# A change to a kernel

A Trainium2 kernel in raw Bass. Each change is traced through the code before it is run; then its result is given, and at the end why.

## The inputs

From the reference program:

~~~python
D_MODEL = 1024
BATCH = 1
SEQ = 512
DEPTH = 1
GRID_W = 64
CTX_LEN = 256
NA_HEADS = 8
NA_HEAD_DIM = 64
NA_WIDTH = NA_HEADS * NA_HEAD_DIM
NA_KH = 8
NA_KW = 16
NA_QB_W = 16
NA_KB_W = NA_QB_W + NA_KW
NA_NCB = GRID_W // NA_QB_W
HG_HEADS = 4
HG_DK = 128
HG_WIDTH = HG_HEADS * HG_DK
HG_CHUNK = 64
MIX_WIDTH = NA_WIDTH + HG_WIDTH
IN_COLS = 3 * NA_WIDTH + 5 * HG_WIDTH
PEER_HEADS = 8
PEER_NKEYS = 128
PEER_EXPERTS = PEER_NKEYS * PEER_NKEYS
PEER_TOPK = 16
PEER_DQ = 256
PEER_BLOCK = 128
N_MOD = 6
EPS = 1e-6
DEPTH_2 = 2
BLOCK = 128
RET_HEADS = 4
RET_DIM = 128
SB_HEADS = 8
SB_DIM = 64
DIFF_HEADS = 8
DIFF_DIM = 64
REL_BUCKETS = 32
REL_MAX_DIST = 128
D_FF = 2816
CONV_W = 3
ALPHA = (2 * DEPTH_2) ** 0.25
BETA = (8 * DEPTH_2) ** -0.25
LN_EPS = 1e-5
ROPE_BASE = 10000.0
RET_W = RET_HEADS * RET_DIM
SB_W = SB_HEADS * SB_DIM
EVEN_IN = 4 * RET_W + 3 * SB_W
EVEN_SPLITS = [RET_W, 2 * RET_W, 3 * RET_W, 4 * RET_W, 4 * RET_W + SB_W, 4 * RET_W + 2 * SB_W]
def setup_inputs(seed=0):
    out = dict(first_inputs(seed))
    for name, value in second_inputs(seed + 1).items():
        if name != "x":
            out[name + "_2"] = value
    return out
def setup_inputs(seed=0):
    import zlib
    import numpy as np
    out = dict(_drawn_inputs(seed))
    spreads = {}
    factors = {'b_mod': 4.555,
     'norm1': 4.495,
     'norm2': 13.128,
     'na_rpb': 8.0,
     'hg_lb': 4.556,
     'hg_norm': 5.717,
     'lam_q1_2': 8.0,
     'lam_k1_2': 8.0,
     'lam_q2_2': 42.44,
     'lam_k2_2': 33.528,
     'subln_g_2': 27.516,
     'conv_b_2': 6.339}
    for name, (base, spread) in spreads.items():
        noise = np.random.default_rng([zlib.crc32(name.encode()), seed]).standard_normal(out[name].shape)
        drawn = base * np.exp(spread * noise) if base else spread * noise
        out[name] = jnp.asarray(drawn.astype(out[name].dtype))
    for name, factor in factors.items():
        out[name] = (out[name] * factor).astype(out[name].dtype)
    return out
~~~

## The kernel

This version passes the check below. Parts that the changes do not touch are left out, as marked.

~~~python
from contextlib import ExitStack
import concourse.bass as bass
import numpy as np
from concourse import mybir
F32 = mybir.dt.float32
F32R = mybir.dt.float32r
U32 = mybir.dt.uint32
U8 = mybir.dt.uint8
ALU = mybir.AluOpType
ACT = mybir.ActivationFunctionType
AX = mybir.AxisListType
P = 128
D = 1024
KT = D // P
S = 512
C = 256
GRID_W, ROWS = 64, 8
NA_HEADS, NA_KH, NA_KW, QB, KB = 8, 8, 16, 16, 32
NCB = GRID_W // QB
# ... lines 20 to 23 left out
PEER_HEADS, NKEYS, TOPK = 8, 128, 16
SLOTS = PEER_HEADS * TOPK
TT = S // P
RET_HEADS, SB_HEADS, DIFF_HEADS = 4, 8, 8
D_FF = 2816
FT = D_FF // P
# ... lines 30 to 34 left out
LN_MIN = 2.0 ** -63
LN_EXP, SILU = "natural_log_exp_and_others", "silu_and_others"
# ... lines 37 to 46 stand in the diff
            ("up0", 2 * FT), ("down0", FT),
            ("dq", 8), ("dk", 8), ("dv", 8), ("out_o", 8), ("up1", 2 * FT), ("down1", FT)]
FIRST, NCHUNK = {}, 0
for _name, _n in SECTIONS:
    FIRST[_name] = NCHUNK
    NCHUNK += _n
COPIES_AFTER, _n = {}, 0
for _c in range(FIRST["q"], FIRST["rq"]):
    if _c < FIRST["q"] + 3:
        _more = 0
# ... lines 57 to 66 stand in the diff
SPLIT_FROM, _n = {}, 0
for _name, _tiles in [("h1", KT), ("hc", KT), ("mix1", KT), ("h2", KT), ("x2", KT), ("mix2", KT), ("x3", KT), ("x4", KT),
                      ("mix3", KT), ("x5", KT)]:
    SPLIT_FROM[_name] = _n
    _n += _tiles
NORM_FROM = {name: KT * j for j, name in enumerate(("h1", "hc", "h2", "x2", "x3", "x4", "x5", "out"))}
# ... lines 73 to 77 left out
for _name, _n in PARAMS:
    PCOL[_name] = (NPAR, _n)
    NPAR += _n
def build(nc, t):
    ctx = ExitStack()
    place = {}
    with ctx:
# ... lines 85 to 93 left out
        def sem(name):
            return ctx.enter_context(nc.semaphore(name))
        RING = sb("RING", [P, NSLOT, BLK * P])
        RHI = sb("RHI", [P, NSLOT, BLK * P], F32R)
        XL, XC = sb("XL", [P, KT, S]), sb("XC", [P, KT, C])
        HL, HC = sb("HL", [P, KT, S]), sb("HC", [P, KT, C])
        AR = sb("AR", [P, 30720])
        PAR = sb("PAR", [P, NPAR])
        IDN, ONES = sb("IDN", [P, P]), sb("ONES", [P, P])
        IDN_R = sb("IDN_R", [P, P], F32R)
        MOD = sb("MOD", [P, 48, 2])
# ... lines 105 to 108 left out
        RLO, HL_R, HC_R, XC_R = (over(n, F32R) for n in ("RING", "HL", "HC", "XC"))
        RHI_F = over("RHI", F32)
        PS = ctx.enter_context(nc.psum_tensor("PS", [P, 8 * 512], F32))
        PEER_UV = nc.dram_tensor("peer_uv", (NKEYS * NKEYS, 2 * D), F32, kind="Internal").ap()
        def bank(b, a=0, n=512):
            return PS[:, b * 512 + a:b * 512 + a + n]
        def ar(a, n):
            return AR[:, a:a + n]
# ... lines 117 to 121 left out
        chunk_used = sem("chunk_used")
# ... lines 123 to 133 left out
        class Steps:
            def __init__(self, eng, s):
                self.eng, self.s, self.n = eng, s, 0
            def done(self, ins):
                ins.then_inc(self.s, 1)
                self.n += 1
# ... lines 140 to 166 left out
        H1S, HCS, H2S = (over_mix, HL_R), (XC_R, HC_R), (parts_at(8192), parts_at(12288))
        MIXS, X2S, X4S = (parts_at(8192), over_mix), (over_mix, HL_R), (parts_at(16384), parts_at(20480))
        XFS = (parts_at(22528), parts_at(26624))
        FACTS = (parts_at(0, FT), parts_at(FT * S, FT))
# ... lines 171 to 175 left out
        FULL = ar(FT * S, FT * S).rearrange("p (a b) -> p a b", a=FT)
# ... lines 177 to 192 left out
        HLF, HCF, XCF = (x[:].rearrange("p k s -> p (k s)") for x in (HL, HC, XC))
# ... lines 194 to 203 left out
        NA_STEPS = NA_HEADS // 2 * NCB
# ... lines 205 to 212 left out
        HT = ar(0, 4096).rearrange("p (a b) -> p a b", a=TT)
        KEYS = ar(4096, 2048).rearrange("p (a b) -> p a b", a=16)
        Q2 = ar(6144, 2048).rearrange("p (a b) -> p a b", a=4)
        SCALL = ar(16384, 2048 * TT).rearrange("p (t a b) -> p t a b", t=TT, a=16)
        SC = [SCALL[:, j] for j in range(TT)]
        SC2 = ar(24576, 2048).rearrange("p (a b) -> p a b", a=16)
        V16 = ar(26624, 256).rearrange("p (a b) -> p a b", a=16)
        I16 = ar(26880, 256).bitcast(U32).rearrange("p (a b) -> p a b", a=16)
        I16F = ar(27136, 256)
        TOP = ar(27392, 128).rearrange("p (a b) -> p a b", a=8)
        POS, POSH, POSL = (ar(27520 + 128 * j, 128).bitcast(U32) for j in range(3))
        POSHF, POSLF, SEL1, SEL2, EXPV = (ar(27904 + 128 * j, 128) for j in range(5))
        SUMV = ar(28544, 8)
        IDX = XCF[:, 0:512].bitcast(U32)
# ... lines 227 to 235 stand in the diff
        DECAY = four(19456)
        PAST, NPAST, NTRI, NONE = (ar(21504 + 128 * j, 128) for j in range(4))
        SDEC = NP_
        RO = EW[:, 0:2048].rearrange("p (a b) -> p a b", a=4)
        RSQ = HLF[:, 0:2048].rearrange("p (a b) -> p a b", a=4)
        RST = HLF[:, 2048:4096].rearrange("p (a b) -> p a b", a=4)
        SBL, SBP = [HLF[:, 0:SBW], EW[:, 0:SBW]], [HLF[:, SBW:2 * SBW], EW[:, SBW:2 * SBW]]
        SBA = [HLF[:, 2 * SBW:3 * SBW], ar(14336, SBW), ar(14336 + SBW, SBW)]
# ... lines 244 to 246 left out
        DQL, DKL = over("AR", F32R, [P, KT, S], 0), over("AR", F32R, [P, KT, S], 4096)
        DK, STRIP = eight(4096), eight(12288)
        DQH = over("AR", F32R, [P, KT, S], 24576)
        DKH = [over("AR", F32R, [P, S], 28672 + S * h)[:] for h in range(4)] + [
# ... lines 251 to 258 left out
        DNM, DRS, DRI = SMALL[:, 0:64], SMALL[:, 64:128], SMALL[:, 128:192]
# ... lines 260 to 283 left out
        ho = {k: sem(f"ho_{k}") for k in ("o", "sq", "sum", "root")}
        wq_evac, ht_full, ht_evac = sem("wq_evacuated"), sem("ht_full"), sem("ht_evacuated")
# ... lines 286 to 291 stand in the diff
        tile_added = sem("tile_added")
        strip_split = sem("strips_split")
# ... lines 294 to 297 left out
        up_sems = {k: sem(f"up_{k}") for k in ("c", "half", "evac", "sg", "full", "high", "act", "down")}
        up = [{"use": l, **up_sems} for l in range(2)]
        df = {k: sem(f"df_{k}") for k in ("lam", "lams", "lame", "late", "s", "max", "exp", "w", "t", "wt", "av", "o",
                                          "squares", "root", "scaled", "scaled_last", "turned")}
        dv_evac = sem("dv_evacuated")
# ... lines 303 to 308 stand in the diff
            sp.dma_start(PAR[:], t["par"]).then_inc(par_in, 16)
            sp.dma_start(XL[:], t["xl"]).then_inc(s_in, 16)
            sp.dma_start(XC[:], t["xc"]).then_inc(s_in, 16)
            sp.dma_start(IDN[:], t["ident"]).then_inc(s_in, 16)
            sp.dma_start(ONES[:], t["ones"]).then_inc(s_in, 16)
            for c in range(FIRST["rq"]):
                if c >= NSLOT:
                    sp.wait_ge(chunk_used, c - NSLOT + 1)
# ... lines 317 to 319 left out
            with sp.Fori(FIRST["rq"] // NSLOT, NCHUNK // NSLOT) as g:
                for j in range(NSLOT):
                    sp.wait_ge(chunk_used, g * NSLOT + (j - NSLOT + 1))
                    sp.dma_start(RING[:, j, :], t["wstream"][g * NSLOT + j]).then_inc(w_landed[j], 16)
            sp.wait_ge(phase, 4 * 17)
            sp.dma_start(t["out"], XL[:]).then_inc(s_out, 16)
            sp.wait_ge(s_out, 16)
# ... lines 327 to 332 stand in the diff
            pool.dma_start(XCF, t["level_masks"]).then_inc(s_hm, 16)
            pool.wait_ge(s_bt, 16)
            for i in range(2 * NA_STEPS):
                pair, b = divmod(i // 2, NCB)
                h = 2 * pair + i % 2
                off = QB * b - KC0[b]
# ... lines 339 to 345 stand in the diff
            pool.wait_ge(s_hm, 16)
            pool.tensor_copy(HM, XCF).then_inc(masks_ready, 1)
            pool.memset(MROWS[2], 0.0).then_inc(phase, 1)
            pool.wait_ge(phase, 4 * 3)
            for d in range(2):
# ... lines 351 to 353 left out
                for y in range(14):
                    m, half = 1 << (y // 2), y % 2
# ... lines 356 to 359 left out
                    lo, hi = slice(0, m), slice(m, 2 * m)
# ... lines 361 to 367 left out
                for n, b in enumerate(HG_BLOCKS):
                    if n in (2, 4):
                        after(pool, s, "qk", 13 if n == 2 else 14, 14)
                    u = slice(4 * b, 4 * b + 4)
# ... lines 372 to 393 stand in the diff
            barrier(pool, 9)
            pool.wait_ge(proj[1], 8)
            pool.wait_ge(s_even, 64)
            rotary(pool, steps, RK, RKR, HCF)
            barrier(pool, 10)
            for src, turned in ((SBQ, SBQ_TURNED), (SBK, SBK_TURNED)):
                for r, to in zip(HALVES, HALVES[::-1]):
                    pool.dma_start(turned[to], src[r]).then_inc(sb_turned, 16)
# ... lines 402 to 405 left out
            for h in range(DBY_POOL):
                pool.wait_ge(df["root"], h + 1)
                for ib in range(TT):
                    o = DO[:, h, P * ib:P * ib + P]
                    ins = pool.tensor_scalar(o, o, DROOT[:, TT * h + ib:TT * h + ib + 1], None, ALU.mult)
                ins.then_inc(df["scaled"], 1)
# ... lines 412 to 414 left out
        def _(pe):
            def split(name, k):
                pe.wait_ge(x_split, SPLIT_FROM[name] + k + 1)
            def parts(c, k):
# ... lines 419 to 425 stand in the diff
                for k in range(KT if together else 0):
                    if lead is not None:
                        lead(k)
                    split(name, k)
                    for i in range(together):
                        mm = three_passes(to(i), parts(c + i, k), tile(xs, k), pe, k == 0, k == KT - 1)
# ... lines 432 to 438 stand in the diff
                    if b >= 3:
                        if isinstance(free, dict):
                            after(pe, free, "res", b - 2, KT)
                        else:
                            pe.wait_ge(free, b - 2)
                    for k in range(KT):
                        mm = three_passes(to(b), parts(c + i, k), tile(xs, k), pe, k == 0, k == KT - 1)
                    if xs2 is not None:
                        for k in range(KT):
# ... lines 448 to 457 stand in the diff
                    pe.wait_ge(free, base)
                for j in range(4):
                    pe.wait_ge(w_split, nth_split(c + j) + 1)
                    for i, (xs, cols) in enumerate(stationary):
# ... lines 462 to 465 left out
                    mm.then_inc(chunk_used, 1)
# ... lines 467 to 488 left out
            def modulation(c, which, b):
# ... lines 490 to 495 left out
                mm.then_inc(chunk_used, len(which))
# ... lines 497 to 501 left out
            main, side = (lambda i: bank(i % 3)), (lambda i: bank(3 + i % 3, 0, C))
# ... lines 503 to 521 left out
            free = proj[0]
# ... lines 523 to 526 left out
                b = tiles(FIRST[name], 4, H1S, "h1", main, free, b, HCS, side)
            b = tiles(FIRST["hq"], 4, H1S, "h1", main, free, b)
            pe.wait_ge(free, b - 4)
            for i in range(10):
                pe.wait_ge(free, b - 2)
# ... lines 532 to 537 left out
                b = tiles(FIRST[name], 4, H1S, "h1", main, free, b, HCS, side)
            b = token_tiles(FIRST["i"], [(H1S, token_columns(n)) for n in range(4)]
                            + [(HCS, token_columns(n)) for n in range(2)], 0, free, b)
            pe.wait_ge(free, b)
# ... lines 542 to 591 left out
            for d in range(2):
# ... lines 593 to 595 left out
                for x in range(16):
                    half = x % 2
# ... lines 598 to 647 left out
            def turn_tokens(i):
                tt, half = divmod(i, 2)
                if i >= 3:
                    pe.wait_ge(ht_evac, i - 2)
                for j in range(4):
# ... lines 653 to 660 stand in the diff
                if q >= 2:
                    pe.wait_ge(pk_sc, q - 1)
                for tt in range(TT):
# ... lines 664 to 681 stand in the diff
            passing(pe, 9)
            keep_clock(5, 13)
            free = proj[1]
            b = 0
            for name in ("rq", "rk", "rg", "sq", "sk"):
                b = tiles(FIRST[name], 4, X2S, "x2", main, free, b)
# ... lines 688 to 702 left out
            def rt_values(t):
                pair, j = divmod(t, TT)
                for y in range(2):
# ... lines 706 to 709 left out
                    pe.matmul(bank(3 + y, P * j, S - P * j), RV[:, j, P * h:P * h + P],
                              SDEC[(2 * t + y) % 4][:, 0:S - P * j], start=(j == 0), stop=(j == TT - 1),
                              skip_group_check=True).then_inc(rt["av"], 1)
# ... lines 713 to 745 left out
            def sb_weights(h):
# ... lines 747 to 750 left out
                def add(bb, at, n, lhs, a):
                    for x in SBS[h % 2]:
                        mm = pe.matmul(bank(b + bb, at, n), lhs, x[:, a:a + n], start=False, stop=True,
                                       skip_group_check=True)
                    return mm
                pe.matmul(bank(b, 0, 512), IDN_R[:], npast.unsqueeze(1).to_broadcast([P, 4, P]), start=False, stop=True,
                          skip_group_check=True)
# ... lines 758 to 794 left out
            def ffn(l):
# ... lines 796 to 810 left out
                c, follow = FIRST[f"down{l}"], mean(ln[2 * l + 1])
# ... lines 812 to 838 left out
            free = proj[2]
# ... lines 840 to 918 left out
        def _(act):
            steps = Steps(act, act_step)
            def chunk(c):
                act.wait_ge(chunk_used, c + 1)
# ... lines 923 to 934 left out
            def scale(s, gain, shift, to):
# ... lines 936 to 962 left out
            for k in range(KT):
                act.wait_ge(ctx_scaled, k + 1)
                act.activation(HC[:, k, :], HC[:, k, :], ACT.Identity, scale=A1[:, k, 1:2],
                               bias=MOD[:, k, 1:2]).then_inc(norm_out, 1)
            barrier(act, 1)
            free = proj[0]
            b = 0
            def done(ins):
                ins.then_inc(free, 1)
            for i in range(4):
                chunk(FIRST["q"] + i)
                done(act.activation(QT[:, i, :].rearrange("p (b r c) -> p r b c", b=NCB, r=ROWS),
                                    bank(b % 3).rearrange("p (r b c) -> p r b c", r=ROWS, b=NCB), ACT.Copy,
                                    scale=0.125))
# ... lines 977 to 1015 left out
            for t in range(NA_STEPS + 2):
                if t >= 2:
                    for x in range(2):
# ... lines 1019 to 1021 left out
                        act.activation(NPT[x], bank(4 + x), ACT.Copy).then_inc(na["pt"], 1)
# ... lines 1023 to 1031 left out
            for d in range(2):
# ... lines 1033 to 1044 left out
                for n in range(6 + 2):
# ... lines 1046 to 1049 left out
                    if n >= 2:
                        b = HG_BLOCKS[n - 2]
                        after(act, s, "kt", n - 1, 6)
                        act.activation(Z[d][:, 512 * b:512 * b + 512], bank(b), ACT.Copy).then_inc(s["kz"], 1)
# ... lines 1054 to 1056 left out
            for h in range(HG_HEADS):
                act.wait_ge(ho["o"], h + 1)
                act.activation(HLF[:, 512 * h:512 * h + 512], bank(h), ACT.Copy)
                act.activation(HLF[:, 2048 + 512 * h:2560 + 512 * h], bank(h), ACT.Square).then_inc(ho["sq"], 1)
# ... lines 1061 to 1063 left out
            evacuate_rows(1, FIRST["mod2"], 6)
            evacuate_rows(2, FIRST["mod2"] + 16, 7)
# ... lines 1066 to 1111 stand in the diff
            free = proj[1]
            b = 0
            for name, dst, func, by in (("rq", RQ, ACT.Copy, 1.0), ("rk", RK, ACT.Copy, 1.0), ("rg", RG, ACT.Silu, 1.0),
                                        ("sq", SBQ, ACT.Copy, 0.125), ("sk", SBK, ACT.Copy, 1.0)):
                for i in range(4):
                    chunk(FIRST[name] + i)
                    act.activation(dst[:, i, :], bank(b % 3), func, scale=by).then_inc(free, 1)
                    b += 1
            for name, dst, first in (("rv", RV, 4), ("sv", SV, 0)):
                chunk(FIRST[name] + 3)
                for i in range(TT):
                    act.activation(dst[:, i, :], bank(first + i), ACT.Copy).then_inc(free, 1)
            barrier(act, 10)
            act.preload_act_table_set(LN_EXP)
            for h in range(RET_HEADS):
                act.wait_ge(rt["av"], 2 * TT * (h // 2) + 2 * TT - 1 + h % 2)
                act.activation(RO[:, h, :], bank(3 + h % 2), ACT.Copy).then_inc(rt["o"], 1)
# ... lines 1129 to 1161 left out
            def ffn(l):
                u, cw, cb = up[l], PCOL["conv_w"][0] + 3 * 2 * FT * l, PCOL["conv_b"][0] + 2 * FT * l
                c0 = FIRST[f"up{l}"]
                def pair(g, j):
                    for x in (2 * j, 2 * j + 1):
                        act.wait_ge(chunk_used, g * BLK + (c0 + x + 1))
                        if x == 2 * j:
                            act.wait_ge(u["act"], g * 4 + (FT * l + j + 1))
                        act.activation(HL[:, x, :], bank(x % 4), ACT.Identity,
                                       scale=PAR[:, bass.ds(g * BLK + (cw + 2 * 2 * FT + x), 1)],
# ... lines 1172 to 1185 left out
            free = proj[2]
            b = 0
            for x in range(2):
                chunk(FIRST["dv"] + 4 * x + 3)
                for i in range(TT):
                    act.activation(DV[:, i, 512 * x:512 * x + 512], bank(4 - 4 * x + i), ACT.Copy).then_inc(dv_evac, 1)
# ... lines 1192 to 1198 left out
            for i in range(n_df + 4):
# ... lines 1200 to 1208 left out
                if 2 <= i < n_df + 2:
# ... lines 1210 to 1214 left out
                    act.activation(DWT[k % 2][:, 0:n], bank(4 + k % 2, 0, n), ACT.Copy).then_inc(df["wt"], 1)
                if i >= 4:
                    k = i - 4
                    act.wait_ge(df["av"], k + 1)
                    act.activation(DO[:, k // TT, P * (k % TT):P * (k % TT) + P], bank(6 + k % 2, 0, P), ACT.Copy,
                                   scale=DRI[:, 2 * k:2 * k + 1]).then_inc(df["o"], 1)
# ... lines 1221 to 1229 left out
        def _(dve):
            steps = Steps(dve, dve_step)
            def split_chunk(c, g=0, per=0):
                hi, lo, x = (r[:, c % NSLOT, :] for r in (RHI, RLO, RING))
                n = nth_split(c)
                dve.wait_ge(w_landed[c % NSLOT], g * (16 * per // NSLOT) + 16 * (c // NSLOT + 1))
                dve.tensor_copy(hi, x).then_inc(w_high, 1)
                dve.wait_ge(w_high, g * per + (n + 1))
                dve.tensor_tensor(lo, x, hi.bitcast(F32), ALU.subtract).then_inc(w_split, 1)
            ahead = NSLOT - 1
# ... lines 1240 to 1338 left out
            for d in range(2):
# ... lines 1340 to 1356 left out
                for y in range(14):
                    m, a = 1 << (y // 2), 1024 * (y % 2)
                    view = lambda x: x[:, a:a + 1024].rearrange("p (n m) -> p n m", m=2 * m)
                    lo, hi = slice(0, m), slice(m, 2 * m)
# ... lines 1361 to 1401 left out
            for k in range(KT):
                if k + ahead < KT:
                    split_chunk(FIRST["out"] + k + ahead)
                dve.wait_ge(chunk_used, FIRST["out"] + k + 1)
                dve.scalar_tensor_tensor(XL[:, k, :], bank(k % 3), MOD[:, 16 + k, 0:1], XL[:, k, :], ALU.mult,
                                         ALU.add).then_inc(n2["res"], 1)
            first_chunks("wq")
            normed(n2, "h2", HL, H2S)
            barrier(dve, 7)
# ... lines 1411 to 1423 stand in the diff
                    steps.done(dve.max(V16[:, q, 0:8], sc[:, q, :]))
                    between(q % 2)
# ... lines 1426 to 1447 stand in the diff
                vv = V16.rearrange("p (h x) k -> p h x k", x=2)[:, h0:h1]
                grid = [P, h1 - h0, TOPK, TOPK]
                steps.done(dve.tensor_tensor(cand[:, h0:h1].rearrange("p h (a b) -> p h a b", a=TOPK),
# ... lines 1451 to 1453 left out
                pos = POS.rearrange("p (h k) -> p h k", h=PEER_HEADS)
                for h in heads:
                    steps.done(dve.max(TOP[:, h, 0:8], cand[:, h, :]))
                    between(h % 2)
# ... lines 1458 to 1476 stand in the diff
                steps.wait()
                steps.done(dve.tensor_copy(POSHF[:, cols], POSH[:, cols]))
# ... lines 1479 to 1481 left out
                keys = I16F.rearrange("p (h x a) -> p h x a", x=2, a=TOPK)[:, h0:h1]
                for e, rank in ((eq, POSHF), (eq2, POSLF)):
# ... lines 1484 to 1492 left out
                for e, sel in ((eq, SEL1), (eq2, SEL2)):
# ... lines 1494 to 1496 left out
                one = slice(SLOTS * tt + lo, SLOTS * tt + hi)
# ... lines 1498 to 1503 stand in the diff
                steps.wait()
                steps.done(dve.reciprocal(total, total))
                steps.wait()
                dve.tensor_tensor(GATE[:, one].rearrange("p (h k) -> p h k", k=TOPK), by_head(EXPV),
# ... lines 1508 to 1526 stand in the diff
                if k == KT - 1:
# ... lines 1528 to 1537 stand in the diff
            add_tile(TT - 1, lambda k, ins: ins.then_inc(nf["res"], 1))
# ... lines 1539 to 1541 left out
            chunks("rq", ahead)
# ... lines 1543 to 1601 left out
            def mix_out(name, s, *norm):
                c = FIRST[name]
                residual(s, c, KT, ahead, lambda k: k, lambda k: dve.wait_ge(chunk_used, c + k + 1), *norm)
            def ffn(l, *norm):
                u, cw, c0 = up[l], PCOL["conv_w"][0] + 3 * 2 * FT * l, FIRST[f"up{l}"]
                def pair(g, j):
                    for x in (2 * j, 2 * j + 1):
                        split_chunk(c0 + x + ahead, g, BLK)
                        dve.wait_ge(u["c"], g * BLK + (2 * FT * l + x + 1))
                        dve.scalar_tensor_tensor(HL[:, x, 1:S], bank(x % 4, 0, S - 1),
                                                 PAR[:, bass.ds(g * BLK + (cw + 2 * FT + x), 1)], HL[:, x, 1:S],
                                                 ALU.mult, ALU.add).then_inc(u["half"], 1)
                        dve.wait_ge(u["half"], g * BLK + (2 * FT * l + x + 1))
# ... lines 1615 to 1618 left out
                    hi, lo, x = (f[:, bass.ds(g * 4 + j, 1), :].rearrange("p a s -> p (a s)") for f in FACTS + (FULL,))
                    dve.tensor_tensor(x, HL[:, 2 * j, :], HL[:, 2 * j + 1, :], ALU.mult).then_inc(u["full"], 1)
                    dve.wait_ge(u["full"], g * 4 + (FT * l + j + 1))
                    dve.tensor_copy(hi, x).then_inc(u["high"], 1)
                    dve.wait_ge(u["high"], g * 4 + (FT * l + j + 1))
                    dve.tensor_tensor(lo, x, hi.bitcast(F32), ALU.subtract).then_inc(u["act"], 1)
# ... lines 1625 to 1629 left out
                def ready(k):
                    last = FT * k + FT - 1
                    if last % BLK == BLK - 1:
                        dve.wait_ge(chunk_used, FIRST[f"down{l}"] + last // BLK + 1)
                    else:
                        tiles = [(FT * n + FT - 1) % BLK != BLK - 1 for n in range(KT)]
# ... lines 1636 to 1644 left out
            for c in range(16):
# ... lines 1646 to 1650 left out
                else:
                    hi, lo = (DKH[h], DKL[:, h, :]) if c >= 8 else (DQH[:, h, :], DQL[:, h, :])
# ... lines 1653 to 1694 left out
                    split_tile(DK[:, h, :], DKH[h], DKL[:, h, :], df["late"])
# ... lines 1696 to 1820 left out
~~~

## The check

Each version is built for the chip and then run in the instruction-level simulator with its race detector on. The run must end, and the outputs must be finite and agree with the reference within bounds. A version can fail by a data race, a semaphore race, a deadlock, NaN or inf, wrong values, a read of memory that it has not written, or a refusal by the build. The simulator fills memory that was never written with NaN and refuses most reads of bytes that still belong to an earlier tile.

## Change 1, to the kernel above

~~~diff
--- before.py
+++ after.py
@@ -37,10 +37,12 @@
 BLK = 8
 NSLOT = 4
 NROW = 8
-PARTS = [(0, 0, SLOTS // 2), (0, SLOTS // 2, SLOTS)] + [(j, 0, SLOTS) for j in range(1, TT)]
-EXP_AT = [24, 88] + [SLOTS * j + 56 for j in range(1, TT - 1)]
+PARTS = [(0, 16 * a, 16 * b) for a, b in ((0, 1), (1, 2), (2, 4), (4, 8))] + [(j, 0, SLOTS) for j in range(1, TT)]
+EXP_AT = [0, 0, 18, 36, 94, 184, 312]
+EARLY, EARLY_IN_WQ, EARLY_FROM = 24, 18, 6
 COPY_ROWS = 256
 COPIES = 2 * NKEYS * NKEYS // COPY_ROWS
+POOL_COPIES = NA_HEADS // 2 * NCB + 12
 SECTIONS = [("mod1", 16), ("q", 4), ("k", 4), ("v", 4), ("hq", 4), ("zf", 4), ("zb", 4), ("i", 4), ("g", 4),
             ("mod2", 24), ("mod3", 8), ("out", 8), ("wq", 16),
             ("rq", 4), ("rk", 4), ("rg", 4), ("sq", 4), ("sk", 4), ("rv", 4), ("sv", 4), ("out_e", 8),
@@ -57,10 +59,10 @@
     elif _c < FIRST["mod2"]:
         _more = 2 if _c % 2 == 0 or _c % 3 == 0 else 1
     else:
-        _more = 2 if _c % 4 == 0 and _c < FIRST["out"] else 1
+        _more = 2 if _c % 4 == 0 and _c < FIRST["out"] else int(_c < FIRST["wq"] + 4)
     COPIES_AFTER[_c] = range(_n, _n + _more)
     _n += _more
-assert _n + NA_HEADS // 2 * NCB == COPIES
+assert _n + POOL_COPIES == COPIES
 WHOLE = [(FIRST[_name], dict(SECTIONS)[_name]) for _name in ("mod1", "mod2", "mod3")]
 def nth_split(c):
     return c - sum(n for first, n in WHOLE if first < c)
@@ -227,9 +229,12 @@
         GATE, RAW, GA = XCF[:, 512:1024], XCF[:, 1024:1536], XCF[:, 1536:2048]
         ROWS_UV = [ar(4096 + 2 * D * j, 2 * D) for j in range(6)] + [
             RHI_F[:, 2 * j:2 * j + 2, :].rearrange("p a b -> p (a b)") for j in range(2)]
+        SC2_FIRST = HCF[:, 0:1024].rearrange("p (a b) -> p a b", a=8)
         WEIGHT = HCF[:, 1152:1664]
+        EARLY_ROWS = [ar(28672, 2 * D), ar(24576, 2 * D), HLF[:, 0:2 * D], HLF[:, 2 * D:4 * D]]
+        NEARLY = len(EARLY_ROWS)
         NSCALED = 6
-        SCALED = [HLF[:, D * j:D * j + D] for j in range(4)] + [ar(28672 + D * j, D) for j in range(2)]
+        SCALED = [ar(28672 + D * j, D) for j in range(2)] + [HLF[:, D * j:D * j + D] for j in range(4)]
         four = lambda a: ar(a, 2048).rearrange("p (a b) -> p a b", a=4)
         RQ, RK, RG, SBQ, SBK, RV, SV, RQR, RKR = (four(2048 * j) for j in range(9))
         COS, SIN = ar(18432, 512), ar(18944, 512)
@@ -286,6 +291,7 @@
         pk_s, pk_sc, pk_top, pk_exp, pk_idx = (sem(f"pk_{k}") for k in ("s", "sc", "top", "exp", "idx"))
         uv_copied, uv_copied_late = sem("peer_uv_copied"), sem("peer_uv_copied_late")
         row_landed = [sem(f"row_landed{j}") for j in range(NROW)]
+        early_landed = [sem(f"early_row_landed{j}") for j in range(NEARLY)]
         dotted = sem("rows_dotted")
         gelu, weight_ready, gate_ready = sem("gelu"), sem("weight_ready"), sem("gate_ready")
         row_scaled, scaled_used = sem("row_scaled"), sem("scaled_row_used")
@@ -303,6 +309,16 @@
         def copy_rows(eng, i, done):
             rows, x = slice(COPY_ROWS * (i // 2), COPY_ROWS * (i // 2 + 1)), i % 2
             eng.dma_start(PEER_UV[rows, D * x:D * x + D], t[("peer_u", "peer_v")[x]][rows]).then_inc(done, 16)
+        def row(n):
+            return EARLY_ROWS[n % NEARLY] if n < EARLY else ROWS_UV[n % NROW]
+        def row_signal(n):
+            if n < EARLY:
+                return early_landed[n % NEARLY], 16 * (n // NEARLY + 1)
+            return row_landed[n % NROW], 16 * ((n - EARLY) // NROW + 1)
+        def scaled_row(n):
+            return row(n)[:, D:2 * D] if n < EARLY else SCALED[n % NSCALED]
+        def sum_bank(tt, k):
+            return bank(4 - 2 * (tt % 2) + k // 4, P * (k % 4), P)
         nc_block = ctx.enter_context(nc.Block())
         @nc_block.sync
         def _(sp):
@@ -327,6 +343,7 @@
         @nc_block.gpsimd
         def _(pool):
             steps = Steps(pool, pool_step)
+            late = iter(range(COPIES - POOL_COPIES, COPIES))
             barrier(pool, 1)
             pool.dma_start(BT, t["na_bias"]).then_inc(s_bt, 16)
             barrier(pool, 2)
@@ -339,7 +356,9 @@
                 if i >= 4:
                     pool.wait_ge(na["s"], i - 3)
                 if i % 2 == 0:
-                    copy_rows(pool, COPIES - 1 - i // 2, uv_copied_late)
+                    copy_rows(pool, next(late), uv_copied_late)
+                if i % 8 == 3:
+                    copy_rows(pool, next(late), uv_copied_late)
                 pool.tensor_tensor(NBM[i % 4].rearrange("p (k j) -> p k j", k=NA_KH), BT[:, h, :, QB - off:QB - off + KB],
                                    par("na_mask")[:, KB * b:KB * b + KB].unsqueeze(1).to_broadcast([P, NA_KH, KB]),
                                    ALU.add).then_inc(na["bias"], 1)
@@ -372,22 +391,32 @@
                     pool.tensor_tensor(eu[:, u], bu[:, u, last:last + 1].to_broadcast([P, 4, P]), bu[:, u],
                                        ALU.subtract).then_inc(s["d"], 1)
                 barrier(pool, 4 + d)
+            for _ in range(4):
+                copy_rows(pool, next(late), uv_copied_late)
             barrier(pool, 6)
             pool.dma_start(KEYS, t["keys"]).then_inc(s_keys, 16)
+            pool.wait_ge(chunk_used, FIRST["out"] + KT)
+            for i in late:
+                copy_rows(pool, i, uv_copied_late)
             barrier(pool, 7)
-            pool.wait_ge(uv_copied, 16 * (COPIES - NA_STEPS))
-            pool.wait_ge(uv_copied_late, 16 * NA_STEPS)
-            pool.wait_ge(chunk_used, FIRST["wq"] + 16)
-            pool.wait_ge(pk_s, 16)
+            pool.wait_ge(uv_copied, 16 * (COPIES - POOL_COPIES))
+            pool.wait_ge(uv_copied_late, 16 * POOL_COPIES)
             for i, (tt, lo, hi) in enumerate(PARTS):
                 pool.wait_ge(pk_idx, i + 1)
                 for j in range(lo, hi):
                     n = SLOTS * tt + j
-                    if n >= NROW:
+                    if n == 2:
+                        pool.wait_ge(ht_full, 2 * TT)
+                    if n == EARLY:
+                        pool.wait_ge(chunk_used, FIRST["wq"] + 16)
+                        pool.wait_ge(pk_s, 16)
+                    if NEARLY <= n < EARLY:
+                        pool.wait_ge(scaled_used, n - NEARLY + 1)
+                    if n >= EARLY + NROW:
                         pool.wait_ge(row_scaled, n - NROW + 1)
-                    pool.indirect_dma_start(ROWS_UV[n % NROW], None, PEER_UV,
+                    pool.indirect_dma_start(row(n), None, PEER_UV,
                                             bass.IndirectOffsetOnAxis(ap=IDX[:, n:n + 1], axis=0)
-                                            ).then_inc(row_landed[n % NROW], 16)
+                                            ).then_inc(row_signal(n)[0], 16)
             barrier(pool, 8)
             for dst, name in ((COS, "cos"), (SIN, "sin"), (ar(19456, 2048), "decay"), (ar(21504, 512), "sb_masks")):
                 pool.dma_start(dst, t[name]).then_inc(s_even, 16)
@@ -419,7 +448,7 @@
                 return part(RHI, c, P * k, P), part(RLO, c, P * k, P)
             def tile(xs, k, cols=slice(None)):
                 return [x[:, k, cols] for x in xs]
-            def tiles(c, n, xs, name, to, free, base=0, xs2=None, to2=None, follow=None, lead=None):
+            def tiles(c, n, xs, name, to, free, base=0, xs2=None, to2=None, follow=None, lead=None, lag=2):
                 together = 3 if base == 0 else 0
                 if together:
                     pe.wait_ge(w_split, nth_split(c + together - 1) + 1)
@@ -432,7 +461,8 @@
                         if k == KT - 1:
                             mm.then_inc(chunk_used, 1)
                 if together and follow is not None:
-                    follow(0)
+                    for i in range(together - lag):
+                        follow(i)
                 for i in range(together, n):
                     pe.wait_ge(w_split, nth_split(c + i) + 1)
                     b = base + i
@@ -448,10 +478,10 @@
                             mm = three_passes(to2(b), parts(c + i, k), tile(xs2, k), pe, k == 0, k == KT - 1)
                     mm.then_inc(chunk_used, 1)
                     if follow is not None and i >= 2:
-                        follow(i - 2)
+                        follow(i - lag)
                 if follow is not None:
-                    follow(n - 2)
-                    follow(n - 1)
+                    for i in range(n - lag, n):
+                        follow(i)
                 return base + n
             def token_tiles(c, stationary, first, free, base):
                 if free is not None:
@@ -653,8 +683,8 @@
                     mm = pe.transpose(bank(3 + i % 3, P * j, P), HL[:, 4 * half + j, P * tt:P * tt + P], IDN[:])
                 mm.then_inc(ht_full, 1)
             def key_scores(q):
-                if q < 2 * TT:
-                    turn_tokens(q)
+                for i in range(2 * q, 2 * q + 2) if q < TT else ():
+                    turn_tokens(i)
                 if q == 0:
                     pe.wait_ge(s_keys, 16)
                 pe.wait_ge(wq_evac, q + 1)
@@ -664,18 +694,24 @@
                     mm = pe.matmul(bank(6 + q % 2, P * tt, P), Q2[:, q % 4, P * tt:P * tt + P], KEYS[:, q, :], start=True,
                                    stop=True)
                 mm.then_inc(pk_s, 1)
-            tiles(FIRST["wq"], 16, H2S, "h2", main, wq_evac, follow=key_scores)
-            for tt in range(TT):
-                if tt >= 2:
-                    pe.wait_ge(tile_added, tt - 1)
-                for j in range(SLOTS):
-                    n = SLOTS * tt + j
-                    pe.wait_ge(row_scaled, n + 1)
-                    for k in range(KT):
-                        mm = pe.matmul(bank(2 * (tt % 2) + k // 4, P * (k % 4), P), SCALED[n % NSCALED][:, P * k:P * k + P],
-                                       IDN[:], start=(j == 0 and k % 4 == 0), stop=(j == SLOTS - 1), is_transpose=True,
-                                       skip_group_check=True)
-                    mm.then_inc(scaled_used, 1)
+                a = 2 * (q - EARLY_FROM)
+                for n in range(a, a + 2) if 0 <= a < EARLY_IN_WQ else ():
+                    add_slot(n)
+            def add_slot(n):
+                tt, j = divmod(n, SLOTS)
+                if n == 0:
+                    pe.wait_ge(ht_evac, 2 * TT)
+                pe.wait_ge(row_scaled, n + 1)
+                for k in range(KT):
+                    mm = pe.matmul(sum_bank(tt, k), scaled_row(n)[:, P * k:P * k + P], IDN[:],
+                                   start=(j == 0 and k % 4 == 0), stop=(j == SLOTS - 1), is_transpose=True,
+                                   skip_group_check=True)
+                mm.then_inc(scaled_used, 1)
+            tiles(FIRST["wq"], 16, H2S, "h2", main, wq_evac, follow=key_scores, lag=1)
+            for n in range(EARLY_IN_WQ, SLOTS * TT):
+                if n % SLOTS == 0 and n >= 2 * SLOTS:
+                    pe.wait_ge(tile_added, n // SLOTS - 1)
+                add_slot(n)
             barrier(pe, 8)
             for k in range(KT):
                 rms(nf)(k)
@@ -1066,46 +1102,53 @@
             barrier(act, 6)
             rms(n2, lambda k: A2[:, k:k + 1], lambda k: MOD[:, 24 + k, 0:1], HL)
             barrier(act, 7)
-            for i in range(16 + 2):
-                if i < 16:
-                    chunk(FIRST["wq"] + i)
-                    if i >= 4:
-                        act.wait_ge(pk_s, i - 3)
-                    act.activation(Q2[:, i % 4, :], bank(i % 3), ACT.Copy).then_inc(wq_evac, 1)
-                if i >= 2:
-                    q = i - 2
-                    if q < 2 * TT:
-                        tt, half = divmod(q, 2)
-                        act.wait_ge(ht_full, q + 1)
-                        act.activation(HT[:, tt, 512 * half:512 * half + 512], bank(3 + q % 3), ACT.Copy).then_inc(ht_evac, 1)
-                    act.wait_ge(pk_s, q + 1)
-                    act.activation(SCALL[:, :, q, :], bank(6 + q % 2).rearrange("p (t b) -> p t b", t=TT),
-                                   ACT.Copy).then_inc(pk_sc, 1)
             def top_exp(i):
                 lo, hi = PARTS[i][1:]
                 act.wait_ge(pk_top, i + 1)
                 act.activation(EXPV[:, lo:hi], EXPV[:, lo:hi], ACT.Exp).then_inc(pk_exp, 1)
-            top_exp(0)
-            for tt in range(TT):
-                for j in range(0, SLOTS, 2):
-                    n = SLOTS * tt + j
-                    if n in EXP_AT:
-                        top_exp(EXP_AT.index(n) + 1)
-                    for i, (tile_of, lo, hi) in enumerate(PARTS):
-                        if (tt, j) == (tile_of, lo):
-                            act.wait_ge(gate_ready, i + 1)
-                    act.wait_ge(dotted, n + 2)
-                    act.activation(GA[:, n:n + 2], RAW[:, n:n + 2], ACT.Gelu).then_inc(gelu, 1)
-                    act.wait_ge(gelu, n // 2 + 1)
-                    for x in range(2):
-                        act.activation(WEIGHT[:, n + x:n + x + 1], GA[:, n + x:n + x + 1], ACT.Copy,
-                                       scale=GATE[:, n + x:n + x + 1]).then_inc(weight_ready, 1)
-                    for x in range(2):
-                        act.wait_ge(weight_ready, n + x + 1)
-                        if n + x >= NSCALED:
-                            act.wait_ge(scaled_used, n + x - NSCALED + 1)
-                        act.activation(SCALED[(n + x) % NSCALED], ROWS_UV[(n + x) % NROW][:, D:2 * D], ACT.Copy,
-                                       scale=WEIGHT[:, n + x:n + x + 1]).then_inc(row_scaled, 1)
+            def scores_out(q):
+                for i in range(2 * q, 2 * q + 2) if q < TT else ():
+                    tt, half = divmod(i, 2)
+                    act.wait_ge(ht_full, i + 1)
+                    act.activation(HT[:, tt, 512 * half:512 * half + 512], bank(3 + i % 3), ACT.Copy).then_inc(ht_evac, 1)
+                act.wait_ge(pk_s, q + 1)
+                act.activation(SCALL[:, :, q, :], bank(6 + q % 2).rearrange("p (t b) -> p t b", t=TT),
+                               ACT.Copy).then_inc(pk_sc, 1)
+            def scale_pair(n):
+                for i, (tt, lo, hi) in enumerate(PARTS):
+                    if n == SLOTS * tt + lo:
+                        act.wait_ge(gate_ready, i + 1)
+                act.wait_ge(dotted, n + 2)
+                act.activation(GA[:, n:n + 2], RAW[:, n:n + 2], ACT.Gelu).then_inc(gelu, 1)
+                act.wait_ge(gelu, n // 2 + 1)
+                for x in range(2):
+                    act.activation(WEIGHT[:, n + x:n + x + 1], GA[:, n + x:n + x + 1], ACT.Copy,
+                                   scale=GATE[:, n + x:n + x + 1]).then_inc(weight_ready, 1)
+                for x in range(2):
+                    act.wait_ge(weight_ready, n + x + 1)
+                    if EARLY <= n < EARLY + NSCALED:
+                        act.wait_ge(scaled_used, EARLY if x or n > EARLY else EARLY - 1)
+                    elif n >= EARLY:
+                        act.wait_ge(scaled_used, n + x - NSCALED + 1)
+                    act.activation(scaled_row(n + x), row(n + x)[:, D:2 * D], ACT.Copy,
+                                   scale=WEIGHT[:, n + x:n + x + 1]).then_inc(row_scaled, 1)
+            for i in range(16):
+                chunk(FIRST["wq"] + i)
+                if i >= 4:
+                    act.wait_ge(pk_s, i - 3)
+                act.activation(Q2[:, i % 4, :], bank(i % 3), ACT.Copy).then_inc(wq_evac, 1)
+                for q in range(max(i - 1, 0) if i > 2 else 0, i if i >= 2 else 0):
+                    scores_out(q)
+                if i in (3, 5):
+                    top_exp(i // 2 - 1)
+                a = 2 * (i - EARLY_FROM)
+                if 0 <= a < EARLY_IN_WQ:
+                    scale_pair(a)
+            scores_out(15)
+            for n in range(EARLY_IN_WQ, SLOTS * TT, 2):
+                if n in EXP_AT:
+                    top_exp(EXP_AT.index(n))
+                scale_pair(n)
             barrier(act, 8)
             rms(nf, lambda k: par("norm_f")[:, k:k + 1], lambda k: 0.0, XL)
             barrier(act, 9)
@@ -1411,13 +1454,16 @@
             dots_made = [0]
             def dots(k):
                 for n in range(dots_made[0], dots_made[0] + k):
-                    dve.wait_ge(row_landed[n % NROW], 16 * (n // NROW + 1))
-                    u = ROWS_UV[n % NROW][:, 0:D]
+                    dve.wait_ge(*row_signal(n))
+                    u = row(n)[:, 0:D]
                     dve.scalar_tensor_tensor(u, u, 1.0, HT[:, n // SLOTS, :], ALU.mult, ALU.mult,
                                              accum_out=RAW[:, n:n + 1]).then_inc(dotted, 1)
                 dots_made[0] += k
+            def dots_to(n):
+                dots(max(n - dots_made[0], 0))
             def first_keys(tt, queries, between):
                 sc = SC[tt]
+                sc2 = (lambda q: SC2_FIRST[:, q % 8, :]) if tt == 0 else (lambda q: SC2[:, q, :])
                 for q in queries:
                     if tt == 0:
                         dve.wait_ge(pk_sc, q + 1)
@@ -1426,22 +1472,24 @@
                 steps.wait()
                 for q in queries:
                     dve.max_index(I16[:, q, 0:8], V16[:, q, 0:8], sc[:, q, :])
-                    steps.done(dve.match_replace(SC2[:, q, :], V16[:, q, 0:8], sc[:, q, :], -3.0e38))
+                    steps.done(dve.match_replace(sc2(q), V16[:, q, 0:8], sc[:, q, :], -3.0e38))
                     between(q % 2)
                 steps.wait()
                 for q in queries:
-                    steps.done(dve.max(V16[:, q, 8:16], SC2[:, q, :]))
+                    steps.done(dve.max(V16[:, q, 8:16], sc2(q)))
                     between(q % 2)
                 steps.wait()
                 for q in queries:
-                    steps.done(dve.max_index(I16[:, q, 8:16], V16[:, q, 8:16], SC2[:, q, :]))
+                    steps.done(dve.max_index(I16[:, q, 8:16], V16[:, q, 8:16], sc2(q)))
                     between(q % 2)
                 steps.wait()
             def best_pairs(i, between):
                 tt, lo, hi = PARTS[i]
                 h0, h1, n = lo // TOPK, hi // TOPK, hi - lo
-                cand, cand2 = (x.rearrange("p (h x) b -> p h (x b)", x=2) for x in (SC[tt], SC2))
-                eq, eq2 = (x[:, h0:h1].rearrange("p h k -> p (h k)") for x in (cand, cand2))
+                cand, cand2 = (x.rearrange("p (h x) b -> p h (x b)", x=2) for x in (SC[tt], SC2 if tt else SC2_FIRST))
+                second = h0 if tt else h0 % 4
+                cand2 = cand2[:, second:second + h1 - h0]
+                eq, eq2 = (x.rearrange("p h k -> p (h k)") for x in (cand[:, h0:h1], cand2))
                 heads, cols = range(h0, h1), slice(lo, hi)
                 both = slice(2 * lo, 2 * hi)
                 steps.done(dve.tensor_copy(I16F[:, both], I16.rearrange("p a b -> p (a b)")[:, both]))
@@ -1458,19 +1506,20 @@
                 steps.wait()
                 for h in heads:
                     dve.max_index(pos[:, h, 0:8], TOP[:, h, 0:8], cand[:, h, :])
-                    steps.done(dve.match_replace(cand2[:, h, :], TOP[:, h, 0:8], cand[:, h, :], -3.0e38))
+                    steps.done(dve.match_replace(cand2[:, h - h0, :], TOP[:, h, 0:8], cand[:, h, :], -3.0e38))
                     between(1)
                 steps.wait()
                 for h in heads:
-                    steps.done(dve.max(TOP[:, h, 8:16], cand2[:, h, :]))
+                    steps.done(dve.max(TOP[:, h, 8:16], cand2[:, h - h0, :]))
                     between(h % 2)
                 steps.wait()
                 for h in heads:
-                    steps.done(dve.max_index(pos[:, h, 8:16], TOP[:, h, 8:16], cand2[:, h, :]))
+                    steps.done(dve.max_index(pos[:, h, 8:16], TOP[:, h, 8:16], cand2[:, h - h0, :]))
                     between(h % 2)
                 by_head = lambda x: x[:, cols].rearrange("p (h k) -> p h k", k=TOPK)
                 dve.tensor_tensor(by_head(EXPV), TOP[:, h0:h1], TOP[:, h0:h1, 0:1].to_broadcast([P, h1 - h0, TOPK]),
                                   ALU.subtract).then_inc(pk_top, 1)
+                print("top", i, dots_made)
                 steps.wait()
                 steps.done(dve.tensor_scalar(POSH[:, cols], POS[:, cols], 4, None, ALU.logical_shift_right))
                 steps.done(dve.tensor_scalar(POSL[:, cols], POS[:, cols], 15, None, ALU.bitwise_and))
@@ -1498,6 +1547,7 @@
                 dve.scalar_tensor_tensor(IDX[:, one], SEL1[:, cols], float(NKEYS), SEL2[:, cols], ALU.mult,
                                          ALU.add).then_inc(pk_idx, 1)
                 between(2)
+                dots_to(EXP_AT[i])
                 dve.wait_ge(pk_exp, i + 1)
                 total = SUMV[:, h0:h1]
                 steps.done(dve.tensor_reduce(total, by_head(EXPV), AX.X, ALU.add))
@@ -1508,19 +1558,30 @@
                                   total.unsqueeze(2).to_broadcast([P, h1 - h0, TOPK]), ALU.mult).then_inc(gate_ready, 1)
             def nothing(k):
                 pass
-            for c in range(ahead, 16):
+            def up_to(n):
+                return lambda k: dots(max(min(k, n - dots_made[0]), 0))
+            split_chunk(FIRST["wq"] + ahead)
+            first_keys(0, range(2), nothing)
+            split_chunk(FIRST["wq"] + ahead + 1)
+            best_pairs(0, nothing)
+            for c in range(ahead + 2, 16):
+                if c == 10:
+                    dve.wait_ge(ht_evac, 2 * TT)
+                dots_to(2 * (c - 9))
                 split_chunk(FIRST["wq"] + c)
+                if c == 8:
+                    best_pairs(1, nothing)
                 if c >= 6:
-                    first_keys(0, [c - 6], nothing)
-            best_pairs(0, nothing)
-            dve.wait_ge(ht_evac, 2 * TT)
-            first_keys(0, range(10, 16), dots)
-            best_pairs(1, dots)
+                    first_keys(0, [c - 4] if c < 8 else [c - 5] if c > 8 else [], nothing)
+            dots_to(14)
+            best_pairs(2, up_to(16))
+            first_keys(0, range(11, 16), up_to(22))
+            best_pairs(3, lambda k: dots(min(k, 1)))
             def add_tile(tt, done):
                 dve.wait_ge(scaled_used, SLOTS * (tt + 1))
                 for k in range(KT):
                     x = XL[:, k, P * tt:P * tt + P]
-                    ins = dve.scalar_tensor_tensor(x, bank(2 * (tt % 2) + k // 4, P * (k % 4), P), MOD[:, 40 + k, 0:1], x,
+                    ins = dve.scalar_tensor_tensor(x, sum_bank(tt, k), MOD[:, 40 + k, 0:1], x,
                                                    ALU.mult, ALU.add)
                     done(k, ins)
             def whole_tile(k, ins):
@@ -1528,10 +1589,12 @@
                     ins.then_inc(tile_added, 1)
             for tt in range(TT):
                 if tt + 1 < TT:
+                    if tt == 0:
+                        dve.wait_ge(scaled_used, EARLY)
                     first_keys(tt + 1, range(16), dots)
                     if tt >= 1:
                         add_tile(tt - 1, whole_tile)
-                    best_pairs(tt + 2, dots)
+                    best_pairs(tt + 4, dots)
                 dots(SLOTS * (tt + 1) - dots_made[0])
             add_tile(TT - 2, whole_tile)
             barrier(dve, 8)
~~~

### Trace

1. The hunks, in order.
- Constants: `PARTS` becomes 7 parts (tile 0 split into heads 0, 1, 2-3, 4-7), with a new `EXP_AT`, `EARLY=24`, `EARLY_IN_WQ=18`, `EARLY_FROM=6` and `POOL_COPIES=28`.
- `COPIES_AFTER`: after the first four `wq` chunks, zero copies.
- Buffers: `SC2_FIRST` (HCF 0:1024), `EARLY_ROWS` (AR 28672 and 24576, HLF halves), `SCALED` reordered.
- Semaphores `early_landed`; helpers `row`, `row_signal`, `scaled_row`, `sum_bank`.
- Pool: iterator `late`, more copies, gather waits changed.
- PE: `lag` in `tiles`, two transposes per key score, `add_slot` inside `wq`.
- ACT: one 16-trip loop with `scores_out`, `top_exp`, `scale_pair`.
- DVE: early `first_keys`/`best_pairs`, `dots_to`, `up_to`, a debug `print`.

2. Copy counts. `COPIES` = 2·16384/256 = 128 and `POOL_COPIES` = 16+12 = 28, so `late` yields 100..127. In the NA loop i runs 0..31: even i gives 16, i%8==3 (3, 11, 19, 27) gives 4, then 4 after the directions, leaving 4 for `for i in late`. The total is 28, matching `pool.wait_ge(uv_copied_late, 16 * POOL_COPIES)`. The sync side must issue 100. Formerly it issued 112 with 16 `wq` chunks at one each; now 4, twelve fewer. The assertion holds.

3. Part and EXP counts. `PARTS` = (0,0,16), (0,16,32), (0,32,64), (0,64,128), then tiles 1..3. `best_pairs(tt + 4)` for tt=0..2 gives indices 4, 5, 6. ACT calls `top_exp(0)` at i=3, `top_exp(1)` at i=5, then n in 18..510 step 2: `EXP_AT.index(n)` at 18, 36, 94, 184, 312 gives 2..6. All even and ≥18, so each is called once.

4. Buffer aliases. AR is 30720 columns. `EARLY_ROWS[0]` is 28672..30720 and `[1]` is 24576..26624, the place of `SC2`. `V16` starts at 26624 and `SUMV` ends at 28552, so neither is touched. `SC2` is first used for tile 1, after `dve.wait_ge(scaled_used, EARLY)`, by which time the PE has read all 24 early rows. `SC2_FIRST` is HCF 0:1024; `WEIGHT` starts at 1152. Is HL, used by early rows 2 and 3, still being read? HLF is the transpose source; `if n == 2: pool.wait_ge(ht_full, 2 * TT)` covers that, since all eight transposes must complete. H2S is in AR 8192..16384, so the `wq` matmuls do not read HL. `ROWS_UV` 4096..16384 and RHI wait on `chunk_used` and `pk_s` at n==EARLY. Rows 0 and 1 land in AR 28672 and 24576 while `wq` runs; `XFS` at 22528..30720 is used only later, after barrier 8. `PEER_UV` copies are waited for before the first gather.

5. Row slots. n=24 uses `ROWS_UV[0]` since 24%8=0, and `row_signal` gives 16·((24-24)//8+1)=16. For n≥32 the wait `row_scaled >= n-7` covers row n-8. For early n in 4..23 `scaled_used >= n-3` means row n-4 was transposed; the in-place scaled half is then free, and the U half was read by the dot that preceded the scale. n=20..23 is the last early set. Each `early_landed` has one gather in flight.

6. SCALED versus early rows. `SCALED[0..1]` are AR 28672.., and n=24 uses index 24%6=0: AR 28672..29696, the U half of early row 0, last held by n=20. `SCALED[1]` is its V half (n=25). `SCALED[2..5]` are HLF, rows 22 and 23. For n=24, x=0: the wait is `EARLY - 1` = 23, so rows 0..22 are transposed, row 20 included. For the rest the wait is 24. At n=30: 25, an ordinary reuse.

The scaled write for n=24 needs `scaled_used` 23, which PE reaches after slots 0..22; no dependency on slot 24.

7. PSUM banks. `main` uses 0..2, transposes 3..5, key scores 6 and 7. `sum_bank(0,k)` is 4+k//4: banks 4 and 5; tile 1 uses 2 and 3; tile 2 again 4 and 5. Slot 0 waits `ht_evac >= 8`, so banks 4 and 5 are evacuated. Tile 1 starts after `wq` finished; bank 2's last `main` evacuation (`wq_evac`) precedes `pk_s` and everything after it. Bank 3's last transpose is i=6. The DVE reads tile sums after `scaled_used >= 128(tt+1)`. Tile 2 waits `tile_added` 1, since n//SLOTS-1 = 1. These close. After the change, the last tile's banks 2 and 3 are read after barrier 8.

Transposes into fp32 PSUM with `start` false accumulate where the `has_written` bit is set, as the previous loop relied on; the set of flags is the same.

8. PE order with `lag=1`. The first three chunks are together; `for i in range(together - lag)` calls `follow(0)`, `follow(1)`. Then i=3 calls `follow(2)` and so on to i=15 calling `follow(14)`, finally `follow(15)`. `key_scores(q)` waits `wq_evac >= q+1`. Does b=i≥3 wait `free >= b-2`? Yes: banks i%3. `key_scores(q)` for q≥2 waits `pk_sc >= q-1`. Transposes i≥3 wait `ht_evac >= i-2`.

9. ACT order against it. ACT trip i=0: evacuates chunk 0; i=1: chunk 1; i=2: `chunk` 2, evacuates, then `range(0, 2)` gives `scores_out(0)`, `(1)`. i=3: `range(2,3)`. i=4: waits `pk_s >= 1`, then `scores_out(3)`; up to i=15 `scores_out(14)`, then 15. PE `follow(0)` needs `wq_evac` 1, available. PE transposes 0,1 then 2,3: i=3 needs `ht_evac` 1, which ACT gives in `scores_out(0)` after `ht_full` 1. In `scores_out(0)` ACT does i=0 and 1, then `pk_s` 1. `follow(1)` is issued before chunk 3, and needs `ht_evac` 1 and `wq_evac` 2. No cycle. Chunk 3 on PE waits `free >= 1`; ACT trip 3 needs chunk 3 used, which follows `follow(1)`. ACT trip 3 then `scores_out(2)`: `follow(2)` comes after PE chunk 3, with `pk_sc >= 1`. Fine.

10. DVE in `wq`. `ahead` is 3. Chunks 0..2 were split by `first_chunks("wq")`; then chunk 3, then `first_keys(0, range(2))` waits `pk_sc >= 2`, given on ACT trip 2, needing `follow(1)`. Next split chunk 4, `best_pairs(0)`: `dots_to(EXP_AT[0])` is none, then `pk_exp >= 1`; ACT gives `top_exp(0)` on trip 3, after `scores_out(2)`. That needs chunk 3 and `follow(2)`: `wq_evac` 3. Available. `RING` reuse: chunk 4's split waits `w_landed`, sync waits `chunk_used` 1. RHI slot rewriting needs chunk 0 used, implied by landing.

Trips c=5: split 5, no keys; c=6: split 6, key 2; c=7: key 3; c=8: split 8, `best_pairs(1)` (head 1, keys 2 and 3), `pk_exp >= 2` from ACT trip 5 `top_exp(1)`. ACT trip 5 needs chunk 5 used and `scores_out(4)`. Both come before chunk 8. c=9: key 4; c=15: key 10; then keys 11..15. Every query once.

11. Dots in `wq`. At c=10, DVE waits `ht_evac >= 8`, given by ACT `scores_out(3)` on trip 4. `dots_to(2)` at c=10 waits rows 0 and 1. Pool gathers n=0 after `uv_copied >= 1600` and `pk_idx` 1. Sync's remaining copies follow `wq` chunks up to the fourth, so they do not need chunk 10. ACT trip 6 needs `dotted` 2 before trip 7's evacuation. Splits made then: up to chunk 9, then DVE does the dots at c=10 without waiting on ACT trip 7. PE at that time: chunk 7 gives `follow(6)`, where `add_slot(0)` waits `row_scaled` 1 from ACT trip 6. ACT trip 6 needs `chunk(6)` and `scores_out(5)`. PE `follow(5)` precedes it. Fine. Gate: `scale_pair(0)` needs `gate_ready` 1, already done.

12. Middle and late trips of the same chain. ACT trip i does pair a=2(i-6); DVE trip c=i+4 has `dots_to(2(c-9))` = 2(i-5) = a+2. c=15 gives 12, covering ACT trip 11. First keys at c: key c-5 needs ACT `scores_out(c-5)` on ACT trip c-4; that trip's pair comes after it. DVE c=14 key 9 needs ACT trip 10, which needs ACT trip 9's pair 6,7 (dotted 8, from c=13). Good. `dots_to(14)` after the loop serves trip 12. `best_pairs(2)` then runs with `up_to(16)`, and `dots_to(EXP_AT[2])` = 18. ACT reaches `top_exp(2)` only at n=18, after trips 13 (14,15) and 14 (16,17). These need dotted 18, and `gate_ready` for n=16 is index 1, done. ACT trip 13's evacuation requires chunk 13, already split. Pool rows 16, 17 need `scaled_used` 13, 14: PE `add_slot(12,13)` in `follow(12)`. `follow(14)` covers 16, 17; 18/2=9 trips, q=6..14. Good.

13. `pk_idx` in part 2. Part 1 covers n=16..31; rows 24..31 wait for `pk_s` 16 and all chunks. Part 2 starts at 32. `first_keys(0, range(11,16), up_to(22))` waits `pk_sc` 16: ACT's `scores_out(15)` follows trip 15. ACT is past that after dots 18. Dots up to 22 need rows 18..21; gather 21 needs `scaled_used` 18: `add_slot(17)` in `follow(14)`. Reachable. Row 18's scale is gated by `top_exp(2)`, whose `pk_top` was signalled. `best_pairs(3)` uses dots of one each, then `dots_to(36)`; ACT must reach 36, needing gate index 2 at n=32, made in `best_pairs(2)`. Inside `best_pairs(3)`, do the dots outrun what ACT may do? ACT at n=36 blocks for `pk_top` 4; before that, dots reach beyond 36 only if the number of `between` calls is large. Heads 4..7: max 4 calls of `min(k,1)` with h%2 gives 2, match_replace 4, max 2, max_index 2, some left-out calls, and `between(2)` 1. From 22 that is at least 33; rows through 36+7 could be gathered anyway (row n needs `row_scaled` n-7). A dot index up to 43 is safe before the exp; the gap is wide. For later parts, `pk_top` is signalled before `between(2)`, and the bound is the count of dots before `pk_top` against `EXP_AT`+8: 94, 184, 312 are hand-tuned, and the print exists to tune them.

14. Part 4 to 6 tested. After part 3, dots stand near 36. Let D be the dots before `pk_top` for tile 1. `first_keys(1)`: three loops with q%2 give 8 each (24), match_replace also q%2 gives 8, so 32 at most. The first `done(dve.max(V16..))` loop is one of these four. So about 68. `best_pairs(4)`: max 4, match_replace 8, max 4, max_index 4: 20, giving 88; the left-out lines may add a few. 94 is above that. ACT stops at n=94 awaiting `pk_top` 5; dots ≤ 102 would be reachable. After it, `dots_to(94)` ensures ACT can reach 94. Then dots to 128; tile 2: 128+52 = 180, near 184. Tile 3: 256+52 = 308, near 312. The consistent +4 against 36 (~32 or 33) agrees. No deadlock: gate for tile 1 at n=128 is made after `pk_exp` 5.

15. `SC2_FIRST` reuse. Part 0 `second` = 0, one head uses rows 0..1; part 1 `second` = 1, rows 2..3; part 2 heads 2-3 use rows 4..7; part 3 second = 0, all 8 rows. Keys q%8: key 8 (row 0) comes at c=13, after part 0. Keys 11..15 rows 3..7 after part 2. `cand2[:, h - h0, :]` is relative, while `eq2` takes all of the sliced `cand2`, of equal size. `cand` overwrites SC[0] rows of heads already done, keys 2h0..2h1. For part 2 that is keys 4..7, done by c=12. The `first_keys` slice `SC2_FIRST[:, q%8, :]` is 128 wide; HCF 0:1024 is 8x128. `SUMV[:, h0:h1]` lies in the same `SUMV`.

16. HCF 0:1024 and other users. HC holds context norms that ended with the `i` section; between there and `wq` the lines are left out, but barrier 7 stands before. `HT` (AR 0..4096) and AR 24576.. may be hgrn buffers, likewise ended by barrier 7. `KEYS` is issued by Pool after barrier 6, unchanged.
The new Pool wait `chunk_used >= FIRST["out"]+KT` sits before `barrier(pool, 7)`: PE makes those chunks before barrier 7 without waiting on Pool's seventh. Closed by `residual` lines waiting on `chunk_used` only.

17. Race on `RAW`/in-place. `dots` writes the U half; ACT scales the V half after `dotted`, in place for early rows and into `SCALED` for the others, and same index PE reads after `row_scaled`. The gather of row n≥32 waits for `row_scaled`, whose ACT follows `dotted`. For n=24..31 the gathers wait `pk_s` 16; `KEYS`, AR 4096.., and `Q2` are finished by then. RHI rows: `chunk_used` 16 covers PE reads, but DVE writes to RHI precede those. Next-section splits `chunks("rq", ahead)` come after barrier 8. `SC2` for tile 1 versus gathers to `EARLY_ROWS[1]`: row 21's slot, ended by `scaled_used` 24.

`pool.wait_ge(scaled_used, ...)` and the other semaphores that the gather loop waits on are monotone with one incrementing engine each. `early_landed[j]` successive DMAs are separated by `scaled_used`, itself after the landing.

18. ACT tables and exp. `top_exp` between Gelu and Copy calls is only table cost. The `print` names `i` and `dots_made`, both in scope when `best_pairs` is built; it has no effect on instructions.

19. Weighing. No fault was met. The riskiest access is `SCALED[0]` at n=24 over early row 0, closed by `act.wait_ge(scaled_used, EARLY if x or n > EARLY else EARLY - 1)`; next are the tuned `EXP_AT` counts, closed by `dots_to(EXP_AT[i])` and the eight-row slack, with a few `between` calls left out. The forecast is a pass, with residual risk of deadlock or a race in left-out lines.

Verdict before the run: it passes the check (chance of passing: 77 in 100).

### Result

The version passed the check.

## Why change 1 passed

A near version deadlocked:

~~~text
DeadlockException: Deadlock detected!
simulate(): machine quiescent with 57 timeline(s) still parked — deadlock:
  core 0 I-16950: parked on SemWait { wait: SyncWait { sync_type: semaphore, id: 186, ant_name: Some("pk_top"), wait_mode: sem_ge_imm, wait_value: Some(5), wait_reg: None }, receive_overhead_ns: 8 }
  core 0 I-21949: parked on SemWait { wait: SyncWait { sync_type: semaphore, id: 191, ant_name: Some("row_landed0"), wait_mode: sem_ge_imm, wait_value: Some(96), wait_reg: None }, receive_overhead_ns: 7 }
[cut]
~~~

From that version to this one:

~~~diff
--- before.py
+++ after.py
@@ -39,5 +39,5 @@
 NROW = 8
 PARTS = [(0, 16 * a, 16 * b) for a, b in ((0, 1), (1, 2), (2, 4), (4, 8))] + [(j, 0, SLOTS) for j in range(1, TT)]
-EXP_AT = [0, 0, 18, 44] + [SLOTS * j + 56 for j in range(TT - 1)]
+EXP_AT = [0, 0, 18, 36, 94, 184, 312]
 EARLY, EARLY_IN_WQ, EARLY_FROM = 24, 18, 6
 COPY_ROWS = 256
@@ -1576,6 +1576,6 @@
             dots_to(14)
             best_pairs(2, up_to(16))
-            first_keys(0, range(11, 16), dots)
-            best_pairs(3, dots)
+            first_keys(0, range(11, 16), up_to(22))
+            best_pairs(3, lambda k: dots(min(k, 1)))
             def add_tile(tt, done):
                 dve.wait_ge(scaled_used, SLOTS * (tt + 1))
~~~

The easiest place to break is the exp schedule. From entry 2 on, ACT runs `top_exp(i)` at row `EXP_AT[i]` and blocks on `act.wait_ge(pk_top, i + 1)`; DVE signals `pk_top` only after the dots made by the `between` calls. Each gather from row 32 on has `pool.wait_ge(row_scaled, n - NROW + 1)`. With ACT stopped at a row E of 24 or more, rows up to E+7 can land, so DVE may make at most E+8 dots before `pk_top`; entry 2 stops at row 18, inside the ring of four early rows, where the limit is 22. This rule comes from the code.

In the near version entry 4 is `SLOTS * 0 + 56` = 56. DVE enters tile 1's search with at least 44 dots, and the printed calls add 32+20, reaching 96 against a limit of 64. The message fits: `pk_top` 5 is entry 4, and `row_landed0` at 96 is row 64, because 16·((64−24)//8+1) = 96. Row 64's gather needs `row_scaled` 57, and ACT had scaled 56. The message does not name engines, but in the printed code only ACT's `top_exp` waits on `pk_top` and only DVE's `dots` waits on `row_landed`.

Here `EXP_AT = [0, 0, 18, 36, 94, 184, 312]` raises that entry to 94 and allows 102 dots, while `up_to(22)` and `lambda k: dots(min(k, 1))` keep tile 0's dots near 36, so the printed calls reach 88. The entries 184 and 312 are the same in both versions; their printed counts are 180 and 308, limits 192 and 320.

On a chip. No chip run of this version is shown, and a pass in the simulator leaves that open.

The trace in hindsight. The forecast was right, and steps 13 and 14 decided it: the limit of 102 dots against a printed 88 is correct.

Step 14's "The consistent +4" is false: on the printed calls the margins are 36−32 = 4, 94−88 = 6, 184−180 = 4 and 312−308 = 4. Step 16's "Closed by `residual` lines" is false: the printed `out` loop waits directly with `dve.wait_ge(chunk_used, FIRST["out"] + k + 1)`; `residual` is called in `mix_out`.

Steps 13 and 14 left open `between` calls in left-out lines; the run settles that they do not exceed the slack. Steps 11 and 16 also rested on left-out copy, barrier or buffer lines; the pass settles those for the simulator.

To carry over. When one engine's stop point is a hand-set row number and another engine signals it only after consuming rows, count the rows consumed before the signal and compare with the stop point plus the ring depth, for every entry of the table.
